# A change to a kernel

A Trainium2 kernel in raw Bass for eight cores. Each change is traced through the code before it is run; then its result is given, and at the end why.

## The inputs

From the reference program:

~~~python
D_MODEL = 1024
BATCH = 16
SEQ = 256
DEPTH = 2
DEC_BATCH = 8
DEC_SEQ = 1024
PAST_LEN = 512
GRID_W = 64
N_EVEN = (DEPTH + 1) // 2
N_ODD = DEPTH // 2
D_MIX = D_MODEL
D_FF = 4 * D_MODEL
EPS = 1e-6
GLA_HEADS = 4
GLA_DK_HEAD = (D_MODEL // 2) // GLA_HEADS
GLA_DV_HEAD = (3 * D_MODEL // 4) // GLA_HEADS
GLA_DK = GLA_HEADS * GLA_DK_HEAD
GLA_DV = GLA_HEADS * GLA_DV_HEAD
GLA_LOWRANK = 16
GLA_TAU = 16.0
GLA_CHUNK = 64
FNET_WIDTH = D_MIX - GLA_DV
FNET_GROUPS = 4
FNET_GROUP_DIM = FNET_WIDTH // FNET_GROUPS
EV_SIZES = (GLA_DK, GLA_DK, GLA_DV, GLA_DV, GLA_LOWRANK, GLA_LOWRANK, FNET_WIDTH)
EV_IN = sum(EV_SIZES)
GMLP_WIDTH = D_MIX // 2
GMLP_GROUPS = 4
GMLP_GROUP_DIM = GMLP_WIDTH // GMLP_GROUPS
GMLP_CHUNK = 128
CONV_WIDTH = D_MIX - GMLP_WIDTH
CONV_K = 3
OD_SIZES = (2 * GMLP_WIDTH, CONV_WIDTH, CONV_WIDTH, CONV_WIDTH)
OD_IN = sum(OD_SIZES)
N_MOD = 6
kernel_name = "hybrid_diffusion_gla_fnet_gmlp_shortconv_step"
def setup_inputs(seed: int = 0) -> dict:
    key = jax.random.key(seed)
    ks = iter(jax.random.split(key, 40))
    nrm = lambda shape, s: jax.random.normal(next(ks), shape, jnp.float32) * s
    D = D_MODEL
    st_shape = (DEC_BATCH, N_EVEN, GLA_HEADS, GLA_DK_HEAD, GLA_DV_HEAD)
    return {
        "x_prompt": nrm((BATCH, SEQ, D), 1.0),
        "x_sample": nrm((DEC_BATCH, DEC_SEQ, D), 1.0),
        "state_gla_fwd": nrm(st_shape, 0.5),
        "state_gla_bwd": nrm(st_shape, 0.5),
        "c": nrm((DEC_BATCH, D), 1.0),
        "c_ctx": nrm((D,), 1.0),
        "ada_w": nrm((DEPTH, D, N_MOD * D), 0.5 * D ** -0.5),
        "ada_b": nrm((DEPTH, N_MOD * D), 0.02),
        "norm_mix_g": 1.0 + nrm((DEPTH, D), 0.02),
        "norm_ffn_g": 1.0 + nrm((DEPTH, D), 0.02),
        "ffn_w1": nrm((DEPTH, D, D_FF), D ** -0.5),
        "ffn_w2": nrm((DEPTH, D_FF, D), D_FF ** -0.5),
        "ev_w_in": nrm((N_EVEN, D, EV_IN), D ** -0.5),
        "ev_w_out": nrm((N_EVEN, D_MIX, D), D_MIX ** -0.5),
        "gla_w2_f": nrm((N_EVEN, GLA_LOWRANK, GLA_DK), GLA_LOWRANK ** -0.5),
        "gla_b2_f": nrm((N_EVEN, GLA_DK), 0.5),
        "gla_w2_b": nrm((N_EVEN, GLA_LOWRANK, GLA_DK), GLA_LOWRANK ** -0.5),
        "gla_b2_b": nrm((N_EVEN, GLA_DK), 0.5),
        "gla_norm_g": 1.0 + nrm((N_EVEN, GLA_DV_HEAD), 0.02),
        "od_w_in": nrm((N_ODD, D, OD_IN), D ** -0.5),
        "od_w_out": nrm((N_ODD, D_MIX, D), D_MIX ** -0.5),
        "gmlp_ws": nrm((N_ODD, GMLP_GROUPS, GMLP_CHUNK, GMLP_CHUNK), GMLP_CHUNK ** -0.5),
        "gmlp_b": 1.0 + nrm((N_ODD, GMLP_GROUPS, GMLP_CHUNK), 0.02),
        "conv_w": nrm((N_ODD, CONV_K, CONV_WIDTH), CONV_K ** -0.5),
        "final_norm_g": 1.0 + nrm((D,), 0.02),
    }
~~~

## The kernel

This version passes the check below. Parts that the changes do not touch are left out, as marked.

~~~python
import contextlib
import numpy as np
import concourse.bass as bass
import concourse.mybir as mybir
from concourse.bass_utils import run_bass_kernel_spmd
F32 = mybir.dt.float32
BF16 = mybir.dt.bfloat16
AF = mybir.ActivationFunctionType
ALU = mybir.AluOpType
NCORES = 8
D = 1024
NSLOT = 3
# ... lines 13 to 15 left out
MO = (2, 0, 1)
# ... lines 17 to 64 left out
        self.at = {k: (i + 1) * step for i, k in enumerate(order or [])}
    def done(self, key):
        self.count += self.step
        if self.fixed:
            assert self.at[key] == self.count, (key, self.at[key], self.count)
        else:
            assert key not in self.at, key
            self.at[key] = self.count
        return self.sem, self.step
# ... lines 74 to 78 left out
    def wait_ge(self, event, key):
        value = event.at[key]
        if self.passed.get(event, 0) >= value:
            return
        if self.due:
            self.engine.wait_ge(*self.due)
        self.passed[event] = value
        self.due = (event.sem, value)
# ... lines 87 to 95 left out
def build():
# ... lines 97 to 125 left out
    with contextlib.ExitStack() as es:
        def sb(name, shape, dt=F32):
            return es.enter_context(nc.sbuf_tensor("sb_" + name, list(shape), dt))
        def event(name, order=None, step=1):
            return Event(nc, es, name, order, step)
# ... lines 131 to 252 left out
        for k, (stage, first, each) in enumerate((
                (0, 12, 1), (0, 20, 1), (1, 8, 1), (1, 16, 1), (2, 0, 2), (2, 4, 2), (2, 8, 2), (3, 0, 2), (3, 4, 2),
                (3, 8, 2), (4, 0, 1), (4, 8, 1), (4, 16, 1), (5, 0, 1))):
            for n in range(8):
                g = first + n // each
                at = (stage, g) if stage in (2, 3, 6, 7) or g < 24 else (stage + 1, g - 24)
                SUMS_AT.setdefault(at, []).append((k, n))
        SUMS = [(k, n) for k in HALVES for n in range(8)]
# ... lines 261 to 263 left out
        NG = 24
# ... lines 265 to 287 left out
        GATE_LAST = 24
# ... lines 289 to 295 left out
        EARLY = {it: FILL[2 * it:2 * it + 1] for it in range(NG)}
        LATER = {it: FILL[2 * it + 1:2 * it + 2] for it in range(NG)}
        EARLY[24], LATER[24] = DFT[0:4], DFT[4:6]
        EARLY[25], LATER[25] = [], [("tr", 8), ("tr", 9), DFT[6], ("tr", 10), ("tr", 11)]
        EARLY[26], LATER[26] = DFT[7:8], [("out", 2, 0), ("out", 2, 1)]
        EARLY[27], LATER[27] = [("out", 2, 2), ("out", 2, 3)], [("tr", 2), ("tr", 3), ("out", 2, 4)]
        EARLY[28], LATER[28] = [("tr", 4), ("tr", 5), ("out", 2, 5)], [("out", 2, 6), ("tr", 0), ("tr", 1), ("out", 2, 7)]
# ... lines 303 to 306 left out
        def norm_step(l, e):
# ... lines 308 to 314 stand in the diff
        SQ0 = [(0, m, c) for m in MO for c in range(8)]
        SQ1 = []
        for n in range(1, 5):
            if n % 2 or n == 4:
# ... lines 319 to 325 stand in the diff
        def context(n, m):
            return (n, m) == (1, MO[0])
        RING = [u for u in SQ1 if not direct(*u[:3]) and not context(*u[:2])]
        sq_at = {u: i for i, u in enumerate(RING)}
        def last_add(n, m, part=0):
            return [u for u in ADDS if u[:2] == (n, m) and u[3] == part][-1]
        def root_tile(n, m):
            return ntm[0] if (n, m) == (4, LASTB) else rstd
        def sq_tile(n, m, c, part):
            if direct(n, m, c):
                return hT[:, c - 4 if m == LASTB else 4 + MO.index(m), 0:512]
# ... lines 337 to 339 left out
        def sum_tile(n, m):
            if (n, m) == (4, LASTB):
# ... lines 342 to 355 left out
        d_ns = [[landing("d_ns%d_%d" % (k, d), range(4)) for d in range(2)] for k in range(2)]
# ... lines 357 to 363 stand in the diff
        UNITS = ([(m, unit) for m in MO[:2] for unit in range(1, 12)] + [(m, unit) for m in MO[:2] for unit in (12, 13)] +
                 [(LASTB, unit) for unit in range(1, 14)])
# ... lines 366 to 372 left out
        TR = [u[1] for it in range(NG + 5) for u in EARLY[it] + LATER[it] if u[0] == "tr"] + [6, 7]
        a_tr = event("a_tr", TR)
        a_gs, a_gl = event("a_gs", [u[1:] for u in DFT[:4]]), event("a_gl", range(2))
        PRE = [("lr", MO[1]), ("fin", MO[1], 0), ("fin", MO[1], 1)] + [("sg", 4 * MO[1] + k) for k in range(4)]
        partial = {u: slots[0][:, i * 1024:(i + 1) * 1024].bitcast(F32) for i, u in enumerate(PRE)}
        a_pre, v_sa = event("a_pre", PRE), event("v_sa", [u[1] for u in PRE if u[0] == "sg"])
        MORE = PRE[0:3]
        v_more = event("v_more", MORE)
        W1G = [(l, hf, b, m, oc) for l in range(2) for hf in range(2) for b in range(2) for m in MO for oc in range(8)]
# ... lines 382 to 403 left out
        v_gl = event("v_gl", [(c2, i) for c2 in range(2) for i in range(2)])
# ... lines 405 to 414 stand in the diff
            RES += [second_key(l, hf, *u) for hf in range(2) for u in SECOND(l, hf)]
        v_res = event("v_res", RES)
        v_nt = event("v_nt", [(n, m, c) for n in range(1, 4) for m in MO for c in range(8)])
        v_sqr = event("v_sqr", W1G)
        v_gc = event("v_gc", [(m, oc) for m in MO for oc in range(4)])
# ... lines 420 to 428 stand in the diff
        p_sx = event("p_sx", [(G, blk) for G in GS if SORD[G % 6] >= 4 for blk in range(2)])
        t_ck, t_cb, t_pre, t_more = event("t_ck"), event("t_cb"), event("t_pre"), event("t_more")
        t_st, t_ada, t_lr, t_fin, t_sg, t_xcs, t_q, t_k, t_v, t_a, t_b, t_tr, t_u, t_sc, t_o = (
            event("t_" + nm) for nm in ("st", "ada", "lr", "fin", "sg", "xcs", "q", "k", "v", "a", "b", "tr", "u", "sc", "o"))
        t_og, t_dft, t_out, t_w1, t_w2, t_gbc, t_z, t_gu, t_gv, t_gm = (
            event("t_" + nm) for nm in ("og", "dft", "out", "w1", "w2", "gbc", "z", "gu", "gv", "gm"))
        PE, ACT, DVE, POOL, SP = (Queue(e) for e in (nc.tensor, nc.scalar, nc.vector, nc.gpsimd, nc.sync))
        psum = {}
        slot_end = {}
        class Banks:
            def __init__(self, banks):
                self.banks = banks
                self.n = 0
            def take(self, key, event_, done_key):
                bank = self.banks[self.n % len(self.banks)]
                self.n += 1
                if bank in emptied:
                    PE.wait_ge(*emptied[bank])
                emptied[bank] = (event_, done_key)
                psum[key] = psf[bank]
                return psum[key]
        emptied = {}
        main, aux = Banks(range(6)), Banks((6, 7))
        quick, carry = Banks(range(4)), Banks((4, 5))
        NORM_AT = {18: ((0, 0), (0, 1), (0, 2)), 19: ((0, 3), (0, 4), (0, 5)), 20: ((0, 6), (0, 7)),
# ... lines 454 to 461 stand in the diff
            return d_x[m][c // 4], "x"
# ... lines 463 to 466 left out
        def tensor_program():
            mm = nc.tensor.matmul
            def stat0(m, c):
                if c == 0:
                    aux.take(("st", 0, m), a_ln, (0, m, 0))
                PE.wait_ge(a_sq, (0, m, c))
                i = SQ0.index((0, m, c)) % 8
                PE(mm(psum["st", 0, m][:], onesb[:], B[:, i * 512:(i + 1) * 512], start=c == 0, stop=c == 7)).then_inc(*t_st.done((0, m, c)))
            def stat(n, m, part=0):
                ps = aux.take(("st", n, m, part), a_ln, (n, m, part))
                cs = cols(n, m, 7, part)
                PE.wait_ge(p_ac, last_add(n, m, part))
                i = PE(mm(ps[:, cs], onesb[:], sum_tile(n, m)[:, cs], start=True, stop=not direct(n, m, 7)))
                for c in range(8):
                    if direct(n, m, c):
                        PE.wait_ge(a_sq, (n, m, c, part))
                        i = PE(mm(ps[:, cs], onesb[:], sq_tile(n, m, c, part)[:, cs], start=False, stop=c == 7))
                i.then_inc(*t_st.done((n, m, part)))
# ... lines 485 to 512 left out
            for i in range(4):
                ps = main.take(("cb", i), a_cb, i)
                PE(mm(ps[:], onesb[0:1, :], srow[:, i * 512:(i + 1) * 512], start=True, stop=True)).then_inc(*t_cb.done(i))
            for c in range(8):
                stat0(2, c)
# ... lines 518 to 522 left out
            for u in FIRST:
                main.take(u, *FREED[u[0]](u))
            def project(u, ps, kc, start, stop):
                if u[0] == "lr":
                    return PE(mm(ps[0:32, :], wC[:, kc, 0:32], hT[:, kc, msl(u[1])], start=start, stop=stop))
# ... lines 528 to 552 stand in the diff
                PE.wait_ge(d_ck[kc], "rows")
                PE.wait_ge(a_sc, 0)
                for b in range(2):
                    for k in range(8):
                        i = PE(mm(ps[:, b * 2:b * 2 + 2], w[:, k, b * 128:(b + 1) * 128], scT[:, k * 2:k * 2 + 2],
                                  start=k == 0, stop=k == 7))
# ... lines 559 to 566 stand in the diff
                    if kc == 7 and u[0] == "lr":
                        i.then_inc(*t_lr.done(2))
                    elif kc == 7 and u[0] == "fin":
                        i.then_inc(*t_fin.done(u[1:]))
# ... lines 571 to 577 stand in the diff
            def by_chunks():
                for u in CHUNKWISE:
                    (main if u in CHUNKWISE[:2] else aux).take(u, *FREED[u[0]](u))
                for kc in range(8):
                    PE.wait_ge(*h_done(0, LASTB, kc))
                    for u in CHUNKWISE:
                        i = project(u, psum[u], kc, kc == 0, kc == 7)
                        if kc == 7 and u[0] == "lr":
                            i.then_inc(*t_lr.done(LASTB))
# ... lines 587 to 590 left out
            for m, unit in UNITS:
# ... lines 592 to 594 left out
                if (m, unit) == (MO[1], 8):
                    for c in range(8):
                        stat0(LASTB, c)
                if m == LASTB and unit <= 4:
# ... lines 599 to 645 left out
            def out_projection(l, m, oc, banks):
# ... lines 647 to 653 left out
                for kc in range(8):
                    if l == 0:
                        rhs = hT[:, kc, msl(m)]
                        if kc < 6:
                            for j in range(4 * m, 4 * m + 4):
                                PE.wait_ge(a_tr, j)
# ... lines 660 to 677 left out
            def fill(u):
# ... lines 679 to 696 left out
                elif kind == "gs":
                    _, sq_, c2 = u
                    d256 = slots[2][:, 7168:8192].rearrange("p (j k n) -> p j k n", j=2, k=2)
                    ps = quick.take(u, a_gs, (sq_, c2))
# ... lines 701 to 707 left out
                elif kind == "gl":
                    _, c2, par = u
                    dv = slots[1][:].rearrange("p (k j t) -> p k j t", k=2, j=8)
                    ps = quick.take(u, *((v_gl, (c2, 1)) if par else (a_gl, c2)))
# ... lines 712 to 717 left out
                    i.then_inc(*t_dft.done(u))
                    slot_end["dft"] = (t_dft, u)
# ... lines 720 to 728 stand in the diff
                    i = PE(nc.tensor.transpose(pv[:, c * 128:(c + 1) * 128], sg[:, j, c * 128:(c + 1) * 128], identb))
                i.then_inc(*t_og.done(j))
            def gate_logits(G):
                h, s = head_of(G)
                ps = quick.take(("a", G), a_ea, G)
# ... lines 734 to 739 left out
            def decay_sums(G):
                h, s = head_of(G)
                ps = quick.take(("b", G), a_enb, G)
# ... lines 743 to 748 left out
            def key_transposes(G):
                h, s = head_of(G)
                ps = quick.take(("kt", G), v_kt, G)
# ... lines 752 to 780 left out
            def outputs(h, g):
                par = h % 2
                at = ats[P2.index((h, g)) % 2]
# ... lines 784 to 798 left out
            for it in range(NG + 5):
# ... lines 800 to 809 left out
                if 0 <= it - 1 < NG:
                    decay_sums(it - 1)
                if 0 <= it - 2 < NG:
# ... lines 813 to 817 left out
            def ffn(l):
                n = 1 + 2 * l
                for hf in range(2):
                    for b in range(2):
                        name = ("w1", l, hf, b)
                        w = v3(slot_of(name), 8, 1024)
                        for mi, m in enumerate(MO):
                            for oc in range(8):
                                if hf == 0 and b == 0 and mi == 0 and oc == (4 if l else 5):
                                    stat(n, MO[2])
                                ps = main.take((name, m, oc), a_relu, (l, hf, b, m, oc))
                                PE.wait_ge(*loaded(name))
                                channels(ps[:], w, oc * 128, 128, n, m).then_inc(*t_w1.done((l, hf, b, m, oc)))
                        slot_end[name] = (t_w1, (l, hf, b, m, oc))
                    for p, u in enumerate(SECOND(l, hf)):
                        b, m, part, o = u
# ... lines 834 to 840 stand in the diff
                        PE.wait_ge(*loaded(name))
                        for kc in range(16):
                            PE.wait_ge(v_sqr, (l, hf, kc // 8, m, kc % 8))
# ... lines 844 to 847 left out
            for e, (m, oc) in enumerate(EVO):
                if e < 8:
                    continue
                if e in NORM_START[0][:2]:
# ... lines 852 to 858 stand in the diff
                for oc in range(8):
                    if mi == 0 and oc == 5:
                        stat(2, MO[2])
                    ps = main.take(("gbc", m, oc), *((a_gb, (m, oc)) if oc < 4 else (v_gc, (m, oc - 4))))
# ... lines 863 to 867 left out
            for oc in range(4):
                for m in MO:
                    ps = main.take(("z", oc, m), v_z, (oc, m))
                    PE.wait_ge(*loaded("odH"))
                    channels(ps[:], wh, oc * 128, 128, 2, m).then_inc(*t_z.done((oc, m)))
                for m in MO:
                    ps = main.take(("gu", oc, m), a_u, (oc, m))
# ... lines 875 to 877 left out
            def spatial(j):
                ps = main.take(("gm", j), v_ga, j)
# ... lines 880 to 884 left out
            for k, j in enumerate(JORD):
                ps = main.take(("gv", j), a_v1, j)
# ... lines 887 to 890 left out
            for e, (m, oc) in enumerate(EVO):
                if e in (12, 20):
                    stat(3, MO[(e - 12) // 8])
                out_projection(1, m, oc, main)
# ... lines 895 to 901 stand in the diff
            def load(name):
                slot, n, src = W[name]
                at = in_slot[slot].index(name)
                if at:
                    POOL.wait_ge(*slot_end[in_slot[slot][at - 1]])
                POOL(dma(out=slots[slot][:, 0:n], in_=src)).then_inc(*d_w[slot].done(name))
            def load_half(k):
# ... lines 909 to 912 left out
                at = k % 2 * 4096
                POOL(dma(out=slots[1][:, at:at + 4096], in_=adt_d[k // 2, k % 2])).then_inc(*d_half[k % 2].done(k))
# ... lines 915 to 925 left out
            def added(n, m, c, part):
# ... lines 927 to 937 left out
                if key == last_add(n, m, part):
                    out = sum_tile(n, m)
                    at = NORMS.index((n, m, 0))
                    if NORMS[at - 2][0] and (n, m) != (4, LASTB):
                        POOL.wait_ge(t_st, NORMS[at - 2])
# ... lines 943 to 945 left out
            def add_all(n, ps):
                for u in [u for u in SQ1 if u[0] == n][ps]:
                    if u in ADDS:
                        added(*u)
# ... lines 950 to 1025 left out
            add_all(2, slice(0, 11))
            load("odH")
            add_all(2, slice(11, 22))
            load("odUV")
            add_all(2, slice(22, 24))
# ... lines 1031 to 1033 left out
            add_all(3, slice(0, 22))
            load(("w2", 1, 0, 0))
            add_all(3, slice(22, 24))
            load(("w2", 1, 0, 1))
            load(("w1", 1, 1, 0))
            load(("w1", 1, 1, 1))
            load(("w2", 1, 1, 0))
            load(("w2", 1, 1, 1))
            add_all(4, slice(0, 32))
        def decay(G, n, blk, d):
            h, s = head_of(G)
            if n == 0:
                G1 = G - 1
                b1 = [i for i, (dd, _) in enumerate(blocks(s - 1)) if dd == d][0]
# ... lines 1048 to 1052 left out
        def sync_program():
            dma = nc.sync.dma_start
            SP(dma(out=pp[:], in_=pp_d)).then_inc(*d_pp.done("pp"))
            SP(dma(out=crow, in_=cr_d)).then_inc(*d_cr.done("row"))
            for i in range(2):
                SP(dma(out=xT[2][:, 4 * i:4 * i + 4, :], in_=x_d[2, :, 4 * i:4 * i + 4, :])).then_inc(*d_x[2][i].done("x"))
            SP(dma(out=cb[:, 0:CB_W2].bitcast(F32), in_=cbc_d)).then_inc(*d_cb.done("cb"))
            for i in range(2):
                SP(dma(out=xT[0][:, 4 * i:4 * i + 4, :], in_=x_d[0, :, 4 * i:4 * i + 4, :])).then_inc(*d_x[0][i].done("x"))
            for d in range(2):
                SP(dma(out=SL[d][0], in_=s0_d[d][0])).then_inc(*d_s0[d].done(0))
            def reload(m):
                for i in range(2):
                    SP(dma(out=xT[m][:, 4 * i:4 * i + 4, :], in_=x_d[m, :, 4 * i:4 * i + 4, :])).then_inc(*d_x2[m][i].done(m))
            for G in GS:
                h, s = head_of(G)
                if s == 4 and h == 2:
                    SP.wait_ge(*slot_end["evH01"])
                    SP(dma(out=slots[1][:].bitcast(F32), in_=dft_d)).then_inc(*d_dft.done("dft"))
                if s >= 4:
                    for blk, (d, g) in enumerate(blocks(s)):
                        SP.wait_ge(p_sx, (G, blk))
                        SP(dma(out=ns_d[d][s - 4, h], in_=St[s - 3][d])).then_inc(*d_ns[s - 4][d].done(h))
                if s == 3 and h < 3:
                    for blk, (d, g) in enumerate(blocks(s)):
                        SP.wait_ge(v_st, (G, 0, blk))
                        SP.wait_ge(p_sp, (G, 0, blk))
                    for d in range(2):
                        SP(dma(out=SL[d][0], in_=s0_d[d][h + 1])).then_inc(*d_s0[d].done(h + 1))
            SP.wait_ge(t_o, (2, 3))
            SP.wait_ge(p_sp, (17, 1, 1))
            reload(2)
            reload(0)
            SP.wait_ge(t_o, (3, 3))
            SP.wait_ge(p_sp, (23, 1, 1))
            reload(1)
            SP(dma(out=gbt, in_=gbs_d)).then_inc(*d_gbs.done("gbs"))
            def wait_y(m, chunks, part):
                for c in chunks:
                    if (m, c, part) in FIN:
                        SP.wait_ge(v_y, (m, c, part))
            for m in MO[:2]:
                for c in range(1, 8, 2):
                    wait_y(m, (c - 1, c), 0)
                    SP(dma(out=y_d[m, :, c - 1:c + 1, :], in_=xT[m][:, c - 1:c + 1, :])).then_inc(*d_y.done((m, c)))
            for part, cs in enumerate(PARTS):
                for c in (3, 7):
                    wait_y(LASTB, range(c - 3, c + 1), part)
                    SP(dma(out=y_d[LASTB, :, c - 3:c + 1, cs], in_=xT[LASTB][:, c - 3:c + 1, cs])).then_inc(*d_y.done((LASTB, c, part)))
            for k in range(2):
                for d in range(2):
                    SP.wait_ge(d_ns[k][d], 3)
            SP.wait_ge(d_y, (MO[2], 7, 1))
            SP.flush()
        def scalar_program():
            def act(out, in_, func, **kw):
                return ACT(nc.scalar.activation(out=out, in_=in_, func=func, **kw))
            def square0(m, c):
# ... lines 1111 to 1115 left out
            def square(n, m, c, part=0):
# ... lines 1117 to 1123 left out
                elif not direct(n, m, c) and sq_at[key] >= 3:
                    n0, m0, c0, part0 = RING[sq_at[key] - 3]
                    ACT.wait_ge(p_ac, (n0, m0, c0 or 1, part0))
                out = sq_tile(*key) if direct(n, m, c) else sq_tile(*key).bitcast(F32)
                act(out[:, cs], xT[m][:, c, cs], AF.Square).then_inc(*a_sq.done(key))
            def root(n, m, part=0):
                cs = cols(n, m, 7, part)
                i = NORMS.index((n, m, part))
                ACT.wait_ge(t_st, (n, m, part if n else 7))
                if (n, m) == (1, MO[0]):
                    ACT.wait_ge(v_ke, NG - 1)
                elif i and n == 0:
                    ACT.wait_ge(v_xh, (MO[i - 1], 7))
                elif n == 4 and m == LASTB:
                    ACT.wait_ge(a_h, (3, LASTB, 7))
                elif n == 4 and m != MO[0]:
                    before = MO[MO.index(m) - 1]
                    ACT.wait_ge(v_y, (before, 7, 0))
                elif i:
                    ACT.wait_ge(v_nt, (*NORMS[i - 1][:2], 7))
                ps = psum["st", n, m, part] if n else psum["st", 0, m]
                act(lnr[:, cs], ps[:, cs], AF.Ln, bias=cst[:, 0:1]).then_inc(*a_ln.done((n, m, part)))
                ACT.wait_ge(a_ln, (n, m, part))
                act(root_tile(n, m)[:, cs], lnr[:, cs], AF.Exp, scale=-0.5).then_inc(*a_root.done((n, m, part)))
# ... lines 1148 to 1178 left out
            def keep_half(u):
                rows = slice(0, 32 if u[0] == "lr" else 128)
                ACT.wait_ge(t_ck, 3)
                ACT.wait_ge(t_pre, u)
                act(partial[u][rows, :], psum["pre", u][rows, :], AF.Copy).then_inc(*a_pre.done(u))
# ... lines 1184 to 1189 left out
            for m, unit in UNITS:
# ... lines 1191 to 1202 left out
                for c in SQ_AFTER.get((m, unit), ()):
                    ACT.wait_ge(*x_done(LASTB, c))
# ... lines 1205 to 1231 left out
            def out_transposes(j):
                ACT.wait_ge(t_og, j)
                ACT(nc.scalar.copy(out=hT[:, 0:6, tsl(j)], in_=psum["tr", j][:].bitcast(BF16)[:, 0:768].rearrange(
                    "p (c t) -> p c t", c=6))).then_inc(*a_tr.done(j))
# ... lines 1236 to 1257 left out
            def output_roots(h, g):
                c0 = h * 12 + 2 * g
                i = P2.index((h, g))
                ACT.wait_ge(t_o, (h, g))
                for jj in range(2):
# ... lines 1263 to 1266 left out
                    act(junk, psum["o", h, g][:, jj * 192:(jj + 1) * 192], AF.Square, scale=192.0 ** -0.5,
                        accum_out=ssq[:, c0 + jj:c0 + jj + 1]).then_inc(*a_ss.done(((h, g), jj)))
                ACT.wait_ge(a_ss, ((h, g), 1))
                act(lns[:, c0:c0 + 2], ssq[:, c0:c0 + 2], AF.Ln, bias=cst[:, 0:1]).then_inc(*a_l2.done((h, g)))
                ACT.wait_ge(a_l2, (h, g))
                act(rs_t[:, c0:c0 + 2], lns[:, c0:c0 + 2], AF.Exp, scale=-0.5).then_inc(*a_rs.done((h, g)))
            for it in range(NG + 5):
# ... lines 1274 to 1283 left out
                for oc in SQ_IT.get(it, ()):
                    ACT.wait_ge(v_res, ("o", 0, MO[0], oc))
                    square(1, MO[0], oc)
            def after_out(l, e):
                n = 1 + 2 * l
                if e < 24:
                    m, oc = EVO[e]
                    ACT.wait_ge(v_res, ("o", l, m, oc))
                    square(n, m, oc)
                if norm_step(l, e):
                    mi, c = norm_step(l, e)
                    if c == 0:
                        root(n, MO[mi])
                    shift(n, MO[mi], c)
            def ffn(l):
                n = 2 + 2 * l
                for hf in range(2):
                    for b in range(2):
                        for mi, m in enumerate(MO):
                            for oc in range(8):
                                e = 24 + mi * 8 + oc
                                key = (l, hf, b, m, oc)
# ... lines 1306 to 1309 left out
                                act(relu_t[i % 2][:], psum[("w1", l, hf, b), m, oc][:], AF.Relu).then_inc(*a_relu.done(key))
                                if hf == 0 and b == 0 and norm_step(l, e):
                                    after_out(l, e)
                    if hf == 0:
# ... lines 1314 to 1324 stand in the diff
                            act(xT[m][:, c, cs], xT[m][:, c, cs], AF.Copy,
                                scale=pp[:, PP_GFIN + c:PP_GFIN + c + 1]).then_inc(*a_xg.done((c, part)))
# ... lines 1327 to 1330 left out
            for e, (m, oc) in enumerate(EVO):
                if e >= 6:
                    after_out(0, e)
                for j in TR_AFTER.get((m, oc), ()):
                    out_transposes(j)
            ffn(0)
            for mi, m in enumerate(MO):
                for oc in range(8):
# ... lines 1339 to 1341 left out
                    if g == 5:
                        root(2, MO[2])
# ... lines 1344 to 1356 left out
            ACT.wait_ge(v_cv, (3, 5))
# ... lines 1358 to 1364 stand in the diff
            def stt(out, a, scalar, b, op0, op1):
# ... lines 1366 to 1368 left out
            def row_sum(k, n):
                i, oc, at = k // 2, 4 * (k % 2) + n // 2, SUMS.index((k, n))
# ... lines 1371 to 1373 left out
                if at >= 2:
                    DVE.wait_ge(v_sum, SUMS[at - 2])
                DVE(nc.vector.scalar_tensor_tensor(out=prod[at % 2][:], in0=w, scalar=1.0, in1=scb[:, n % 2, :], op0=ALU.mult,
# ... lines 1377 to 1402 left out
            def scale(n, m, c):
# ... lines 1404 to 1407 left out
                elif (n, m) == (1, MO[0]):
                    DVE.wait_ge(a_la, NG - 1)
# ... lines 1410 to 1416 left out
            def x_final(n, m, c):
                l = (n - 1) // 2
                DVE.wait_ge(v_res, ("o", l, m, c) if n % 2 else ("f", l, 1, m, c))
# ... lines 1420 to 1426 left out
            for c in range(8):
                for c0 in ((1,), (2, 3, 4, 5), (6, 7), (), (), (), (), ())[c]:
                    unit_rms(2, c0)
# ... lines 1430 to 1439 left out
                DVE(nc.vector.tensor_scalar(out=hT[:, c, msl(2)], in0=xT[2][:, c, :], scalar1=gscT[0][:, 0, c, 0:1],
                                            scalar2=modT[0][:, c, 0:1], op0=ALU.mult,
# ... lines 1442 to 1449 stand in the diff
                        tt(partial[u][rows, :], psum["more", u][rows, :], partial[u][rows, :], ALU.add).then_inc(*v_more.done(u))
            for m, unit in UNITS:
# ... lines 1452 to 1466 left out
                elif unit < 8 and m == MO[1]:
                    u = ("sg", 4 * m + unit - 4)
                    DVE.wait_ge(t_sg, ("a", u[1]))
                    DVE.wait_ge(a_pre, u)
# ... lines 1471 to 1478 left out
            def residual(key, l, b, m, oc, ps, cs=slice(0, 512)):
                stt(xT[m][:, oc, cs], ps[:, cs], modT[l][:, b * 8 + oc, CI[m]:CI[m] + 1], xT[m][:, oc, cs], ALU.mult,
                    ALU.add).then_inc(*v_res.done(key))
            def out_residual(l, m, oc):
# ... lines 1483 to 1486 left out
                else:
                    DVE.wait_ge(v_res, ("f", 0, 1, m, oc))
# ... lines 1489 to 1507 left out
            def key_copy(G):
                DVE.wait_ge(t_tr, G)
                if G >= 2:
                    DVE.wait_ge(t_u, (G - 2, 0 if SORD[(G - 2) % 6] == 3 else 1, 1))
                copy(ktk[G % 2], psum["kt", G][:].bitcast(BF16)[:, 0:512]).then_inc(*v_kt.done(G))
# ... lines 1513 to 1557 left out
            def gated(h, g):
                c0 = h * 12 + 2 * g
# ... lines 1560 to 1578 left out
            for it in range(NG + 5):
                if 0 <= it - 2 < NG - 1:
                    decayed(it - 2)
                if it == GATE_LAST + 1:
                    for h, g in P2A_AT[it]:
                        mask(h, g)
                if it < GATE_LAST:
                    for h, g in P2B_AT.get(it - 1, []):
                        gated(h, g)
                elif it == GATE_LAST + 1:
                    for h, g in P2B_AT[it]:
# ... lines 1590 to 1601 stand in the diff
                        gated(h, g)
                if it == GATE_LAST:
                    decayed(NG - 1)
# ... lines 1605 to 1615 left out
            def ffn(l):
                n = 2 + 2 * l
                for hf in range(2):
                    for b in range(2):
                        for mi, m in enumerate(MO):
                            for oc in range(8):
                                e = 24 + mi * 8 + oc
                                if hf == 0 and b == 0 and norm_step(l, e):
                                    after_out(l, e)
                                key = (l, hf, b, m, oc)
# ... lines 1626 to 1628 left out
                                if l == 0:
                                    for u in SUMS_AT.get((hf * 4 + b, mi * 8 + oc), ()):
                                        row_sum(*u)
                    for p, u in enumerate(SECOND(l, hf)):
                        b, m, part, o = u
                        key = second_key(l, hf, *u)
                        if hf and l == 0:
                            for mi_, c in NORM_AT.get(p, ()):
                                scale(n, MO[mi_], c)
                        DVE.wait_ge(t_w2, key)
                        DVE.wait_ge(v_res, ("f", l, 0, m, b * 4 + o) if hf else ("o", l, m, b * 4 + o))
                        DVE.wait_ge(v_mod, (l, 5))
                        residual(key, l, 5, m, b * 4 + o, psum[key], cols(n, m, b * 4 + o, part) if hf else slice(0, 512))
                        if l == 0:
# ... lines 1643 to 1655 stand in the diff
                tt(x, x, ntm[0][:, cs].unsqueeze(1).to_broadcast([128, c1 + 1 - c0, cs.stop - cs.start]),
                   ALU.mult).then_inc(*v_y.done((LASTB, c1, part)))
            def final(m, c, part=0):
                key = (m, c, part)
                cs = cols(4, m, 7, part)
                DVE.wait_ge(a_root, (4, m, part))
                DVE.wait_ge(v_res, ("f", 1, 1) + (key if part else (m, c)))
                stt(xT[m][:, c, cs], xT[m][:, c, cs], pp[:, PP_GFIN + c:PP_GFIN + c + 1], root_tile(4, m)[:, cs], ALU.mult,
                    ALU.mult).then_inc(*v_y.done(key))
# ... lines 1665 to 1711 left out
            for e, (m, oc) in enumerate(EVO):
                after_out(1, e)
# ... lines 1714 to 1723 stand in the diff
        vector_program()
    return nc
# ... lines 1726 to 1802 left out
~~~

## The check

Each version is built for the chip and then run in the instruction-level simulator with its race detector on. The run must end, and the outputs must be finite and agree with the reference within bounds. A version can fail by a data race, a semaphore race, a deadlock, NaN or inf, wrong values, a read of memory that it has not written, or a refusal by the build. The simulator fills memory that was never written with NaN and refuses most reads of bytes that still belong to an earlier tile.

## Change 1, to the kernel above

~~~diff
--- before.py
+++ after.py
@@ -308,7 +308,8 @@
             return next(((mi, e - e0) for mi, e0 in enumerate(NORM_START[l]) if e0 <= e < e0 + 8), None)
         JORD = [4 * m + k for m in MO for k in range(4)]
         GM_AFTER = {(2, 1): 7, (2, 3): 8, (2, 5): 9, (2, 7): 10, (0, 1): 11}
-        PARTS = (slice(0, 384), slice(384, 512))
+        PARTS = (slice(0, 256), slice(256, 384), slice(384, 512))
+        NP = len(PARTS)
         LASTB = MO[2]
         def cols(n, m, c, part):
             return PARTS[part] if (n, m) == (4, LASTB) else slice(0, 512)
@@ -319,7 +320,7 @@
                 SQ1 += [(n, m, c, 0) for m, c in EVO]
             else:
                 SQ1 += [(n, m, b * 4 + o, 0) for b in range(2) for m in MO for o in range(4)]
-        SQ1 += [(4, LASTB, c, 1) for c in range(8)]
+        SQ1 += [(4, LASTB, c, part) for part in range(1, NP) for c in range(8)]
         def direct(n, m, c):
             return n == 4 and c >= (4 if m == LASTB else 7)
         ADDS = [u for u in SQ1 if u[2] and not direct(*u[:3])]
@@ -357,7 +358,7 @@
         d_y = landing("d_y")
         a_sc, a_table = event("a_sc", [0]), event("a_table", [0])
         a_sq = event("a_sq", SQ0 + SQ1)
-        NORMS = [(n, m, 0) for n in range(5) for m in MO] + [(4, LASTB, 1)]
+        NORMS = [(n, m, 0) for n in range(5) for m in MO] + [(4, LASTB, part) for part in range(1, NP)]
         a_ln, a_root = event("a_ln", NORMS), event("a_root", NORMS)
         H_ACT = [(n, m, c) for n in range(4) for m in MO for c in range(8) if not (n == 0 and m == 2)]
         a_h = event("a_h", H_ACT)
@@ -405,10 +406,10 @@
         p_scale = event("p_scale", range(6))
         def SECOND(l, hf):
             if (l, hf) == (1, 1):
-                return [(b, m, part, o) for m in MO for part in range(2 if m == LASTB else 1) for b in range(2) for o in range(4)]
+                return [(b, m, part, o) for m in MO for part in range(NP if m == LASTB else 1) for b in range(2) for o in range(4)]
             return [(b, m, 0, o) for b in range(2) for m in MO for o in range(4)]
         def second_key(l, hf, b, m, part, o):
-            return ("f", l, hf, m, b * 4 + o) + ((1,) if part else ())
+            return ("f", l, hf, m, b * 4 + o) + ((part,) if part else ())
         RES = []
         for l in range(2):
             RES += [("o", l, m, oc) for m, oc in EVO]
@@ -420,9 +421,10 @@
         v_z = event("v_z", [(oc, m) for oc in range(4) for m in MO])
         v_cv = event("v_cv", [(oc, i) for oc in range(4) for i in range(6)])
         v_ga, v_gm = event("v_ga", JORD), event("v_gm", JORD)
-        FIN = [(m, c, 0) for m in MO[:2] for c in range(8)] + [(LASTB, c, part) for part in range(2) for c in (range(1, 8, 2), (3, 7))[part]]
+        LAST_FINALS = ((1, 3, 5, 7), (3, 7), (3, 7))
+        FIN = [(m, c, 0) for m in MO[:2] for c in range(8)] + [(LASTB, c, part) for part in range(NP) for c in LAST_FINALS[part]]
         v_y = event("v_y", FIN)
-        a_xg = event("a_xg", [(c, part) for part in range(2) for c in range(8)])
+        a_xg = event("a_xg", [(c, part) for part in range(NP) for c in range(8)])
         p_sp = event("p_sp", [(G, n, blk) for G in GS for n in range(2) for blk in range(2)
                               if not (n == 0 and SORD[G % 6] >= 4)])
         p_ac = event("p_ac", ADDS)
@@ -454,8 +456,8 @@
                    22: ((1, 0), (1, 1), (1, 2)), 23: ((1, 3), (1, 4), (1, 5))}
         LAST_AT = {10: ((0, 0), (0, 1)), 11: ((0, 2), (0, 3)), 12: ((0, 4), (0, 5)), 13: ((0, 6), (0, 7)),
                    18: ((1, 0), (1, 1)), 19: ((1, 2), (1, 3)), 20: ((1, 4), (1, 5)), 21: ((1, 6), (1, 7)),
-                   27: ((2, 1),), 28: ((2, 3),)}
-        STAT_AT = ({18: 0, 22: 1}, {9: 0, 17: 1, 26: 2})
+                   26: ((2, 0, 1),), 28: ((2, 0, 3),), 30: ((2, 0, 5),), 32: ((2, 0, 7),), 36: ((2, 1, 3),), 38: ((2, 1, 7),)}
+        STAT_AT = ({18: (0, 0), 22: (1, 0)}, {9: (0, 0), 17: (1, 0), 25: (2, 0), 34: (2, 1)})
         def h_done(n, m, c):
             return (v_h if n == 0 and m == 2 else a_h), (n, m, c)
         def x_done(m, c):
@@ -528,25 +530,29 @@
                 if u[0] == "fin":
                     return PE(mm(ps[:], wC[:, kc, 32 + u[2] * 128:160 + u[2] * 128], hT[:, kc, msl(u[1])], start=start, stop=stop))
                 return PE(mm(ps[:], hT[:, kc, tsl(u[1])], wG[:, kc, :], start=start, stop=stop))
-            def first_half(u):
-                ps = aux.take(("pre", u), a_pre, u)
-                for kc in range(4):
+            def first_half(u, chunks=range(4)):
+                if chunks[0] == 0:
+                    aux.take(("pre", u), a_pre, u)
+                for kc in chunks:
                     PE.wait_ge(*h_done(0, MO[1], kc))
-                    i = project(u, ps, kc, kc == 0, kc == 3)
-                i.then_inc(*t_pre.done(u))
+                    i = project(u, psum["pre", u], kc, kc == 0, kc == 3)
+                if chunks[-1] == 3:
+                    i.then_inc(*t_pre.done(u))
             def next_three(u):
                 ps = aux.take(("more", u), v_more, u)
                 for kc in range(4, 7):
                     PE.wait_ge(*h_done(0, MO[1], kc))
                     i = project(u, ps, kc, kc == 4, kc == 6)
                 i.then_inc(*t_more.done(u))
-            PRE_AHEAD = {4: PRE[0:1], 5: PRE[2:3], 6: PRE[4:6]}
+            PRE_AHEAD = {5: PRE[2:3], 6: PRE[4:6]}
             PRE_BEHIND = {4: PRE[1:2], 5: PRE[3:4], 6: PRE[6:7]}
             for kc in range(8):
+                if kc == 4:
+                    first_half(PRE[0], range(3, 4))
                 for u in PRE_AHEAD.get(kc, ()):
                     first_half(u)
                 if kc == 7:
-                    for u in MORE:
+                    for u in MORE[0:2]:
                         next_three(u)
                 ps = aux.take(("ck", kc), v_pm, kc)
                 w = slots[kc // 4][:, kc % 4 * 2048:(kc % 4 + 1) * 2048].rearrange("p (k n) -> p k n", k=8)
@@ -559,8 +565,15 @@
                 i.then_inc(*t_ck.done(kc))
                 if kc == 1:
                     idle_matmuls(psum["ck", kc - 1], 5)
+                if kc == 2:
+                    for c in range(4, 8):
+                        stat0(0, c)
+                if kc == 3:
+                    first_half(PRE[0], range(3))
                 for u in PRE_BEHIND.get(kc, ()):
                     first_half(u)
+                if kc == 7:
+                    next_three(MORE[2])
                 PE.wait_ge(v_h, (0, 2, kc))
                 for u in FIRST:
                     i = project(u, psum[u], kc, kc == 0, kc == 7)
@@ -571,7 +584,7 @@
                     elif kc == 7:
                         i.then_inc(*t_sg.done(("a", u[1])))
                 if kc == 1:
-                    for c in range(8):
+                    for c in range(4):
                         stat0(0, c)
             slot_end["adaP0"], slot_end["adaP1"] = (v_sa, PRE[-1][1]), (t_ck, 7)
             CHUNKWISE = [("lr", LASTB), ("fin", LASTB, 0), ("fin", LASTB, 1), ("sg", 4 * LASTB)]
@@ -720,9 +733,9 @@
                 elif kind == "out":
                     out_projection(0, u[1], u[2], quick)
                 else:
-                    out_transposes(u[1])
-            def out_transposes(j):
-                ps = quick.take(("tr", j), a_tr, j)
+                    out_transposes(u[1], quick)
+            def out_transposes(j, banks):
+                ps = banks.take(("tr", j), a_tr, j)
                 PE.wait_ge(v_og, ((3, j // 2), 1))
                 pv = ps[:].bitcast(BF16)
                 for c in range(6):
@@ -834,7 +847,7 @@
                         name = ("w2", l, hf, b)
                         w = v3(slot_of(name), 16, 512)
                         if hf == 1 and p in STAT_AT[l]:
-                            stat(n + 1, MO[STAT_AT[l][p]])
+                            stat(n + 1, MO[STAT_AT[l][p][0]], STAT_AT[l][p][1])
                         key = second_key(l, hf, *u)
                         cs = cols(n + 1, m, b * 4 + o, part) if hf else slice(0, 512)
                         ps = main.take(key, v_res, key)
@@ -852,7 +865,7 @@
                     stat(1, MO[NORM_START[0].index(e)])
                 out_projection(0, m, oc, main)
                 for j in TR_AFTER.get((m, oc), ()):
-                    out_transposes(j)
+                    out_transposes(j, aux)
             ffn(0)
             wg = v3(slot_of("odG"), 8, 1024)
             for mi, m in enumerate(MO):
@@ -895,7 +908,7 @@
                 if (m, oc) in GM_AFTER:
                     spatial(JORD[GM_AFTER[m, oc]])
             ffn(1)
-            stat(4, MO[2], 1)
+            stat(4, MO[2], NP - 1)
         tensor_program()
         def gpsimd_program():
             dma = nc.gpsimd.dma_start
@@ -1314,11 +1327,11 @@
                         continue
                     for p, (_, m, c, part) in enumerate([u for u in SQ1 if u[0] == n]):
                         if p in STAT_AT[l]:
-                            root(n, MO[STAT_AT[l][p]])
+                            root(n, MO[STAT_AT[l][p][0]], STAT_AT[l][p][1])
                         if l == 0:
                             for mi_, c_ in NORM_AT.get(p, ()):
                                 shift(n, MO[mi_], c_)
-                        ACT.wait_ge(v_res, ("f", l, 1, m, c, 1) if part else ("f", l, 1, m, c))
+                        ACT.wait_ge(v_res, ("f", l, 1, m, c, part) if part else ("f", l, 1, m, c))
                         square(n, m, c, part)
                         if (n, m) == (4, LASTB):
                             cs = PARTS[part]
@@ -1358,7 +1371,7 @@
             for e in range(24):
                 after_out(1, e)
             ffn(1)
-            root(4, MO[2], 1)
+            root(4, MO[2], NP - 1)
         def vector_program():
             def tt(out, a, b, op):
                 return DVE(nc.vector.tensor_tensor(out=out, in0=a, in1=b, op=op))
@@ -1442,8 +1455,8 @@
                                             op1=ALU.add)).then_inc(*v_h.done((0, 2, c)))
                 for c0 in {2: range(4), 3: range(4, 8)}.get(c, ()):
                     unit_rms(0, c0)
-                if c == 6:
-                    for u in MORE:
+                if c >= 6:
+                    for u in MORE[0:2] if c == 6 else MORE[2:3]:
                         rows = slice(0, 32 if u[0] == "lr" else 128)
                         DVE.wait_ge(t_more, u)
                         DVE.wait_ge(a_pre, u)
@@ -1590,12 +1603,14 @@
                         gated(h, g)
                 for u in EARLY[it]:
                     fill(u)
+                if it == GATE_LAST + 1:
+                    key_copy(it - 2)
                 if 0 <= it - 3 < NG:
                     state_steps(it - 3)
                 if it != GATE_LAST + 1:
                     for h, g in P2A_AT.get(it, []):
                         mask(h, g)
-                if 0 <= it - 2 < NG:
+                if 0 <= it - 2 < NG and it != GATE_LAST + 1:
                     key_copy(it - 2)
                 if it >= GATE_LAST - 1 and it != GATE_LAST + 1:
                     for h, g in P2B_AT.get(it, []):
@@ -1643,13 +1658,14 @@
                             for s in SUMS_AT.get((hf * 4 + 2 + p // 12, p % 12), ()):
                                 row_sum(*s)
                         if hf and l:
-                            for mi_, c in LAST_AT.get(p, ()):
+                            for mi_, *at in LAST_AT.get(p, ()):
                                 if mi_ == 2:
-                                    last_block(c - 1, c, 0)
+                                    last_block(*at)
                                 else:
-                                    final(MO[mi_], c)
-            def last_block(c0, c1, part):
+                                    final(MO[mi_], *at)
+            def last_block(part, c1):
                 cs = PARTS[part]
+                c0 = c1 - (1 if part == 0 else 3)
                 DVE.wait_ge(a_root, (4, LASTB, part))
                 DVE.wait_ge(a_xg, (c1, part))
                 x = xT[LASTB][:, c0:c1 + 1, cs]
@@ -1714,10 +1730,8 @@
                 if (m, oc) in GM_AFTER:
                     spatial(JORD[GM_AFTER[m, oc]])
             ffn(1)
-            for c in (5, 7):
-                last_block(c - 1, c, 0)
-            for c in (3, 7):
-                last_block(c - 3, c, 1)
+            for c in LAST_FINALS[-1]:
+                last_block(NP - 1, c)
         gpsimd_program()
         sync_program()
         scalar_program()
~~~

### Trace

**Step 1. The hunks, in order.**
- `PARTS` goes from two slices to three (0:256, 256:384, 384:512). `NP` is 3.
- `SQ1` gets eight more entries, (4, LASTB, c, 2). `sq_at`, `RING`, `ADDS`, `a_sq` and `p_ac` are built from it.
- `NORMS` gets (4, LASTB, 2), which touches `a_ln`, `a_root` and `t_st`.
- `SECOND(1,1)` and `second_key` carry the part number, which touches `v_res` and `t_w2`.
- `FIN` and `a_xg` are built from `LAST_FINALS` and `NP`.
- `LAST_AT` and `STAT_AT` hold tuples with parts.
- `first_half` is split by chunks. `PRE[0]` moves to kc 3 and the start of kc 4, `MORE[2]` moves behind ck 7, and `stat0(0, 4..7)` moves to kc 2. All use aux banks 6 and 7.
- `out_transposes` takes a bank set; the out-projection tail uses aux.
- The tensor, scalar and vector tails use `NP - 1`.
- The vector program does `MORE[2]` at c 7, does `key_copy` earlier at it 25, and changes the signature of `last_block`.

**Step 2. Second-product order.** MO = (2, 0, 1), so LASTB = 1. `SECOND(1,1)` gives p 0–7 for m=2, 8–15 for m=0, 16–23 for m=1 part 0, 24–31 for part 1, and 32–39 for part 2. `second_key` returns `(part,)`, so keys (…,1) and (…,2) are distinct. `RES` is built from the same function. Scalar waits `("f", l, 1, m, c, part)` and `final` uses only part 0. These agree.

**Step 3. `v_y` order.** `Event.done` asserts `self.at[key] == self.count`, so the order must match. FIN is sixteen keys of m=2,0, then (1,1..7 odd,0), (1,3,1), (1,7,1), (1,3,2), (1,7,2). Vector issues m=2 at p 10–13, m=0 at 18–21, part 0 at 26, 28, 30, 32, part 1 at 36, 38, then part 2 at the tail. `last_block(0,5)` covers c 4–5 and `last_block(1,7)` covers c 4–7. The order agrees.

**Step 4. Statistics order.** `STAT_AT[1]` issues (2,0) at 9, (0,0) at 17, (1,0) at 25, (1,1) at 34, then (1,2) at the tail. NORMS lists them the same way. Stat for part 1 at p 34 needs squares of p 24–31, whose residuals are earlier in PE order. Nothing is circular there.

**Step 5. Who adds the squares of part 2?** `stat` waits `PE.wait_ge(p_ac, last_add(n, m, part))`. For (4,1,2), `direct` is true from c 4, so ADDS holds c = 1, 2, 3 and `last_add` is (4,1,3,2). The adder is gpsimd's `added`, called from `add_all(n, ps)`, which runs over `[u for u in SQ1 if u[0] == n][ps]`. For n = 4 the printed call is `add_all(4, slice(0, 32))`, outside every hunk. Before the change the n=4 list had 24 + 8 = 32 entries, exactly the slice. Now it has 24 + 8 + 8 = 40. Indices 24–31 are part 1, and 32–39 are part 2, which the slice drops. It is the last call printed in `gpsimd_program`.

The adds (4,1,1,2), (4,1,2,2) and (4,1,3,2) are therefore never issued. `p_ac` was made with a fixed order, so `at` already holds their values, as `self.at = {k: (i + 1) * step ...}` shows. A wait on them builds, with no missing-key error, at a count the queue never reaches.

**Step 6. Which wait meets it first?** Scalar `square` for an undirected entry with ring index at least 3 waits `p_ac` for `RING[sq_at[key] - 3]`, with `c0 or 1`. The RING tail is (4,1,0..3,1), (4,1,0..3,2).
- (4,1,0,2) waits on (4,1,1,1): issued.
- (4,1,1,2) waits on (4,1,2,1): issued.
- (4,1,2,2) waits on (4,1,3,1): issued, the last value `p_ac` reaches.
- (4,1,3,2) waits on (4,1,0,2), taken as (4,1,1,2): one above the last reached value, so never met.

ACT stops at square (4,1,3,2). It therefore never issues the later squares, the remaining `a_xg` of part 2, or `root(4, MO[2], 2)`. PE stops in its tail `stat(4, MO[2], 2)` on `p_ac`. DVE's tail `last_block(2, 3)` waits `a_root (4,1,2)`. SP waits `v_y (1,3,2)`. Four queues are held by increments that have no producer.

**Step 7. The output semaphore.** The last wait on it is `SP.wait_ge(d_y, (MO[2], 7, 1))`, unchanged. The stores total 8 + 2·3 = 14, at 16 each if a landing steps as a DMA does, so 224. Key (1,7,1) is the twelfth, 192. The wait could be filled by increments of stores thirteen and fourteen, and it would not cover them. The Trainium skill's DMA page warns that two DMAs in flight sharing one semaphore can satisfy a wait early. This would be a semaphore race, but SP stops earlier, at `wait_y` for part 2, and never reaches the line.

**Step 8. The early PE reorder.** Aux takes alternate: ck0 on 6, ck1 on 7, st(0,0) on 6, ck2 on 7, ck3 on 6, PRE[0] on 7, ck4 on 6. With `stat0(0, 4..7)` placed before ck3, ck3's wait for `a_ln (0,0,0)` follows the full group. Does splitting `PRE[0]` break its accumulation? Its first three matmuls sit in bank 7, and only bank 6 or main banks 0–5 are written until the fourth at the head of kc 4, so no start flag clears its bits. Its chunk waits need `a_h (0,0,0..2)`; the stat that feeds them is complete at kc 2. DVE reaches `unit_rms(0, ...)` at c 2 after `v_h (0,2,2)`. No cycle shows in printed lines; the ACT order of these shifts is left out.

**Step 9. MORE, transposes, key copy.** Takes are more0, more1, ck7, more2. ck7 waits `v_more` of MORE[0], done by DVE at c 6. more2 waits MORE[1], also c 6, and its own consumer is at c 7 behind `v_h`, which needs only ck7. The `v_more` order is unchanged. `out_transposes` on aux shares `emptied` with the other bank sets, so reuse still waits. `key_copy(23)` at it 25 merely runs ahead of `state_steps(22)`; its `t_u` wait is on G 21, and no closed loop shows, though the bodies of those steps are left out.

**Step 10. Weighing.** The missing part-2 adds leave ACT, PE, DVE and SP waiting on every schedule. The `d_y` race lies behind that stop and cannot be met. An early ordering fault in unseen lines is possible but nothing printed supports it. The forecast is a deadlock near the end of the last feed-forward, with ACT on `p_ac` for (4,1,1,2).

Verdict before the run: it deadlocks (chance of passing: 3 in 100).

### Result

The version deadlocked.

~~~text
DeadlockException: Deadlock detected!
simulate(): machine quiescent with 24 timeline(s) still parked — deadlock:
  core 0 I-6437: parked on SemWait { wait: SyncWait { sync_type: semaphore, id: 200, ant_name: Some("p_ac"), wait_mode: sem_ge_imm, wait_value: Some(84), wait_reg: None }, receive_overhead_ns: 29 }
  core 0 I-6879: parked on SemWait { wait: SyncWait { sync_type: semaphore, id: 197, ant_name: Some("v_y"), wait_mode: sem_ge_imm, wait_value: Some(23), wait_reg: None }, receive_overhead_ns: 0 }
  core 0 I-8000: parked on SemWait { wait: SyncWait { sync_type: semaphore, id: 200, ant_name: Some("p_ac"), wait_mode: sem_ge_imm, wait_value: Some(82), wait_reg: None }, receive_overhead_ns: 8 }
[cut]
~~~

## Trying a fix

Steps 5 and 6 found it: `p_ac` ends at 81, while I-8000 wants 82, key (4, 1, 1, 2), and I-6437 wants 84, key (4, 1, 3, 2); `v_y` 23 follows. The slice must reach 40. Step 7's stale `d_y` key needs the same mending.

~~~diff
--- before.py
+++ after.py
@@ -1053,5 +1053,5 @@
             load(("w2", 1, 1, 0))
             load(("w2", 1, 1, 1))
-            add_all(4, slice(0, 32))
+            add_all(4, slice(0, 24 + 8 * (NP - 1)))
         def decay(G, n, blk, d):
             h, s = head_of(G)
@@ -1116,5 +1116,5 @@
                 for d in range(2):
                     SP.wait_ge(d_ns[k][d], 3)
-            SP.wait_ge(d_y, (MO[2], 7, 1))
+            SP.wait_ge(d_y, (MO[2], 7, NP - 1))
             SP.flush()
         def scalar_program():
~~~

The slice now covers all 40 entries, so the three part-2 adds bring `p_ac` to 84 and release the squares, the last statistics and the tail blocks. The final `d_y` wait names the fourteenth store, so it covers every output store. The added work runs for the first time: a column range or a wait in the left-out lines of `added` or `sum_tile` could still suit two parts only. The early order has already run without a reported fault, so a pass is likely. Chance of passing: 90 in 100.

The patched version passed the check.

The run confirms that extending the slice to all 40 entries and moving the last output wait to `NP - 1` suffice; the patched version was not run on a chip. The patch cures the fault: the missing adds are really issued, and all three parts stay. It gives up nothing of the change. The `d_y` hunk was not run alone, so its need rests on the count of stores. No other printed place needs mending.

## Why change 1 failed

The deciding rule comes from the code: a wait on a count that no instruction produces never ends. `Event` fills `self.at` in advance from its order list, so such a wait still builds. Before the change, the literal 32 equalled the 24 + 8 entries of the n=4 list, and that equality protected the passing kernel. A chip would hang too (not run). The debugging page of the Trainium skill names unsatisfiable semaphore waits as a cause of hangs.

The trace in hindsight. Step 5 decided it, and step 6 named the first Scalar wait.

Step 8 is false at "ck0 on 6". The printed `stat0(2, c)` takes aux first, so on printed lines ck0 is on 7 and `PRE[0]` on 6. The alternation and the conclusion stand, subject to left-out lines.

Step 6's vector stop follows from the code, but the three rows printed do not show it.

Step 7's early `d_y` wait (for the twelfth of 14 stores; 192 of 224 if a landing steps by 16) would be a second fault behind the stop (not run). The patched version waits for the last store instead.

Steps 8 and 9 rested partly on left-out lines. The patched version keeps those reorderings and passes, which settles them for the simulator only.

To carry over. When a list that drives waits gains entries, recount every literal slice and last-key wait over that list outside the edited lines; counts filled in advance let a wait build without a producer.
